# A change to a kernel

A Trainium2 kernel in raw Bass. Each change is traced through the code before it is run; then its result is given, and at the end why.

## The inputs

From the reference program:

~~~python
D_MODEL = 1024
BATCH = 1
SEQ = 512
DEPTH = 1
HEAD_DIM = 64
RWKV_HEADS = D_MODEL // HEAD_DIM
RWKV_WIDTH = RWKV_HEADS * HEAD_DIM
DECAY_LORA = 64
AAA_LORA = 64
GATE_LORA = 160
RWKV_COLS = 3 * RWKV_WIDTH + DECAY_LORA + AAA_LORA + GATE_LORA
GN_EPS = 64e-5
ATTN_PAIRS = ((128, 1), (512, 4), (2048, 16))
ATTN_GROUPS = 3
ATTN_HEADS_PER_GROUP = 4
ATTN_HEADS = ATTN_GROUPS * ATTN_HEADS_PER_GROUP
ATTN_WIDTH = ATTN_HEADS * HEAD_DIM
N_BRANCHES = 2
IN_COLS = RWKV_COLS + 3 * ATTN_WIDTH + N_BRANCHES * D_MODEL
D_FF = 2816
RMS_EPS = 1e-6
NEG_INF = -1e30
DEPTH_2 = 2
CTX_LEN = 256
GRID_W = 64
Q_BLOCK = 128
ROPE_THETA = 10000.0
EPS = 1e-6
MLA_HEADS = 6
MLA_Q_RANK = 256
MLA_KV_RANK = 128
MLA_NOPE = 64
MLA_ROPE = 32
MLA_V = 64
MLA_WIDTH = MLA_HEADS * MLA_V
GQA_HEADS = 6
GQA_KV_HEADS = 2
GQA_HEAD_DIM = 64
GQA_WIDTH = GQA_HEADS * GQA_HEAD_DIM
CONV_CH = 256
CONV_K = 31
MIX_WIDTH = MLA_WIDTH + GQA_WIDTH + CONV_CH
L_MLA_KV = 0
L_MLA_KR = L_MLA_KV + MLA_KV_RANK
def setup_inputs(seed=0):
    out = dict(first_inputs(seed))
    for name, value in second_inputs(seed + 1).items():
        if name != "x":
            out[name + "_2"] = value
    return out
def setup_inputs(seed=0):
    import zlib
    import numpy as np
    out = dict(_drawn_inputs(seed))
    spreads = {}
    factors = {'b_gate': 4.732,
     'rwkv_w2': 8.0,
     'rwkv_a0': 5.392,
     'rwkv_ln_b': 8.0,
     'attn_q_norm': 8.0,
     'attn_k_norm': 8.0,
     'ctx_2': 7.542,
     'c_ctx_2': 2.899,
     'norm_w_2': 8.0,
     'b_mod_2': 6.935,
     'mla_q_norm_2': 8.0,
     'mla_w_uq_2': 3.855,
     'mla_kv_norm_2': 8.0,
     'gqa_q_norm_2': 8.0,
     'gqa_k_norm_2': 8.0,
     'conv_dw_b_2': 8.0,
     'conv_ln_w_2': 8.0,
     'conv_ln_b_2': 8.0,
     'conv_pw_b_2': 8.0}
    for name, (base, spread) in spreads.items():
        noise = np.random.default_rng([zlib.crc32(name.encode()), seed]).standard_normal(out[name].shape)
        drawn = base * np.exp(spread * noise) if base else spread * noise
        out[name] = __import__('jax').numpy.asarray(drawn.astype(out[name].dtype))
    for name, factor in factors.items():
        out[name] = (out[name] * factor).astype(out[name].dtype)
    return out
~~~

## The kernel

This version passes the check below. Parts that the changes do not touch are left out, as marked.

~~~python
from contextlib import ExitStack
import numpy as np
import concourse.bass as bass
from concourse import mybir
F32 = mybir.dt.float32
F32R = mybir.dt.float32r
I32 = mybir.dt.int32
ACT = mybir.ActivationFunctionType
ALU = mybir.AluOpType
AX = mybir.AxisListType.X
P = 128
D = 1024
T = 512
TC = 256
TT = T + TC
KT = D // P
HD = 64
# ... lines 18 to 31 left out
AT_TILES = 6
AT_WIDTH = AT_TILES * P
BLOCKS = T // P
# ... lines 35 to 60 left out
    out, at = {}, 0
# ... lines 62 to 75 left out
COL = columns()
# ... lines 77 to 90 left out
def constant_arrays():
# ... lines 92 to 94 left out
    ones = np.ones((P, P), np.float32)
# ... lines 96 to 98 left out
    before = (s < c).astype(np.float32)
    upto = (s <= c).astype(np.float32)
    after = (s > c).astype(np.float32)
# ... lines 102 to 137 left out
class Steps:
# ... lines 139 to 143 left out
    def at(self, name, i=0):
        return self.sem, self.base + self.index[name] + 1 + i * len(self.names)
    def before(self, name, i):
        assert self.base + self.index[name] + 1 > len(self.names), "a wait below one"
# ... lines 148 to 150 left out
    def inc(self, name):
        assert self.names[self.next % len(self.names)] == name, (self.names[self.next % len(self.names)], name)
        self.next += 1
        return self.sem, 1
# ... lines 155 to 160 left out
    def enter(self, eng, mine):
        for name, (sem, count) in self.entry.items():
            if count:
                eng.wait_ge(sem, count)
        if mine != "pe" and self.b0:
            eng.wait_ge(self.k.blocks_used, self.b0)
def block_kernel(nc, xT, ctxT, vec, square, first, levels, trig, lora, wstream, outT):
    nblocks = wstream.shape[0]
    with ExitStack() as ctx:
# ... lines 170 to 183 left out
        at = [-(-nc.sbuf_base // 64) * 64]
# ... lines 185 to 188 left out
        X = fixed("X", [P, KT, T])
# ... lines 190 to 192 left out
        VEC = fixed("VEC", [P, COL["total"]])
        SQC = fixed("SQC", [P, 3 * P])
# ... lines 195 to 197 left out
        at[0] = max(at[0], shared_at + 4 * SC["total"])
        TRIG = nc.alloc_sbuf_tensor_at("TRIG", [P, SC["total"]], F32, offset=shared_at)
        EPS = fixed("EPS", [P, 2])
# ... lines 201 to 205 left out
        at[0] = -(-at[0] // 64) * 64
# ... lines 207 to 219 left out
        psum = [ctx.enter_context(nc.psum_tensor(f"psum{i}", [P, 2, 512], F32)) for i in range(4)]
        bank = [psum[i // 2][:, i % 2, :] for i in range(8)]
        two_banks = [psum[i][:, :, :].rearrange("p a n -> p (a n)") for i in range(4)]
        col = lambda name, i=0, rows=slice(0, P): VEC[rows, bass.ds(COL[name] + i, 1)]
        eye, ones, heads = SQC[:, 0:P], SQC[:, P:2 * P], SQC[:, 2 * P:3 * P]
        def round_block(act, q, i=0, nb=0):
# ... lines 226 to 228 left out
            act.activation(WHI[:, q % 2, :], RAW[:, q % 2, :], ACT.Copy).then_inc(rounded, 1)
        def tile_of(t, slot, u, m=P):
            return t[:, slot, u * P:u * P + m]
        def product(pe, out, slot, units, hi, lo, last):
            mm = None
            for n, (u, kt) in enumerate(units):
                first, end = n == 0, n == len(units) - 1
                pe.matmul(out, tile_of(WHI, slot, u), hi(kt), start=first and last[0], stop=False)
                pe.matmul(out, tile_of(WHI, slot, u), lo(kt), start=False, stop=False)
                mm = pe.matmul(out, tile_of(WLO, slot, u), hi(kt), start=False, stop=end and last[1])
# ... lines 239 to 242 left out
        def block_out(eng, q, i=0, nb=0):
            eng.wait_ge(k.blocks_used, q + 1 + i * nb)
        class Norm:
            def __init__(self, scratch, *groups):
# ... lines 247 to 274 stand in the diff
                    elif g:
# ... lines 276 to 312 stand in the diff
            return Norm((SQ4, HF, STD, RSTD), (lambda t: X[:, t, :], T, lambda t: HHI[:, t, :], lambda t: HLO[:, t, :], lambda t: col(gain, t), None))
        class FFN:
            def __init__(self, norm_col):
                self.norm = plain_norm(norm_col)
                self.up = Stage(k, 4, (), ("silu0", "hi0", "silu1", "hi1"), ("mul0", "lo0", "mul1", "lo1"), FT // 2)
# ... lines 318 to 320 left out
        HHI, HLO = fa("HHI", [P, KT, T], F32R), fa("HLO", [P, KT, T], F32R)
        after_h = fa.at
        GHI, GLO = fa("GHI", [P, FT, T], F32R), fa("GLO", [P, FT, T], F32R)
# ... lines 324 to 330 stand in the diff
            st.enter(pe, "pe")
            with pe.Fori(0, FT // 2) as i:
                for q in range(4):
# ... lines 334 to 352 left out
        def ffn_scalar(act, f):
# ... lines 354 to 356 left out
            with act.Fori(0, FT // 2) as i:
                for n in range(2):
# ... lines 359 to 364 left out
                    act.activation(GHI[:, i * 2 + n, :], GF[:, n, :], ACT.Copy).then_inc(*st.act.inc(f"hi{n}"))
# ... lines 366 to 369 left out
        def ffn_vector(dve, f):
# ... lines 371 to 373 left out
            with dve.Fori(0, FT // 2) as i:
                for n in range(2):
# ... lines 376 to 379 left out
                    dve.wait_ge(*st.act.at(f"hi{n}", i))
                    dve.tensor_tensor(GLO[:, i * 2 + n, :], GF[:, n, :], GHI[:, i * 2 + n, :].bitcast(F32), ALU.subtract)\
                       .then_inc(*st.dve.inc(f"lo{n}"))
# ... lines 383 to 391 left out
        YA = ra("YA", [P, KT, T])
# ... lines 393 to 434 left out
        pbuf_at = ra.at
        PBUF = [ra(f"PBUF{p}", [P, 3, T + 8]) for p in range(2)]
        after_pairs = ra.at
# ... lines 438 to 442 left out
        S_AT, M_AT = ([n for n, kind in enumerate(ROUND_ORDER) if kind == which] for which in "SM")
        PER_LAYER = MODS // LAYERS
        MOD_SUM = ra("MOD_SUM", [P, MODS, 2])
        ROW = 2 * P
# ... lines 447 to 486 left out
        def lora_scalar(act, st):
            st.enter(act, "act")
            act.dma_start(W3S[:, :, :], lora[:, 0:2, :]).then_inc(lora_in, 16)
            for c in range(PRO_BLOCKS):
# ... lines 491 to 495 left out
                act.activation(dst[:, 1:T + 1], bank[c % 8], ACT.Copy).then_inc(*st.act.inc(f"pb{c}"))
# ... lines 497 to 500 left out
        def lora_vector(dve, st):
# ... lines 502 to 507 left out
            dve.tensor_scalar(KA1[:, :], VEC[:, COL["k_a"]:COL["k_a"] + KT], -1.0, 1.0, ALU.mult, ALU.add).then_inc(*V.inc("ka1"))
            for c in range(LORA_BLOCKS):
                dve.wait_ge(*st.act.at(f"pb{c}"))
                dve.tensor_tensor(LDIF[:, c, :], LP[:, c, 0:T], LP[:, c, 1:T + 1], ALU.subtract).then_inc(*V.inc(f"d{c}"))
# ... lines 512 to 525 left out
        def rwkv_tensor(pe, st):
# ... lines 527 to 533 left out
            with pe.Fori(0, PAIRS // 2) as i:
                def modulation(m):
# ... lines 536 to 541 left out
                    slot, out = (st.b0 + M_AT[m]) % 2, bank[7][0:4, 0:ROW]
# ... lines 543 to 555 left out
                def streamed(q):
# ... lines 557 to 559 left out
                    slot, last = (st.b0 + b) % 2, KT - 1
# ... lines 561 to 587 left out
                def head_sums(name, p, out, src, *waits):
                    for w in waits:
                        pe.wait_ge(*w)
                    pe.matmul(out, heads, src, start=True, stop=True).then_inc(*S.inc(f"{name}_{p}"))
# ... lines 592 to 732 left out
        def rwkv_scalar(act, st):
# ... lines 734 to 736 left out
            with act.Fori(0, PAIRS // 2) as i:
                def run(name, p, out, src, func, *waits, **more):
                    for w in waits:
                        act.wait_ge(*w)
                    act.activation(out, src, func, **more).then_inc(*A.inc(f"{name}_{p}"))
                def after(b):
                    round_block(act, st.b0 + b + 2, i, LOOP_BLOCKS)
                def after_mods(*ms):
                    for m in ms:
                        after(M_AT[m])
                        if m % 2:
# ... lines 748 to 751 left out
                            act.activation(ROWS[:, :], bank[7][0:4, 0:ROW], ACT.Copy).then_inc(*A.inc(f"row{g}"))
                def raw(q):
# ... lines 754 to 756 left out
                    act.activation(PBUF[q // 3][:, q % 3, 1:T + 1], bank[6], ACT.Copy).then_inc(*A.inc(f"pb{q}"))
# ... lines 758 to 835 left out
        def rwkv_vector(dve, st):
# ... lines 837 to 843 left out
            with dve.Fori(0, PAIRS // 2) as i:
                def tt(name, out, a, b, op, *waits):
                    for w in waits:
                        dve.wait_ge(*w)
                    dve.tensor_tensor(out, a, b, op).then_inc(*V.inc(name))
# ... lines 849 to 852 left out
                def ts(name, out, a, s1, s2, op0, op1, *waits):
                    for w in waits:
                        dve.wait_ge(*w)
                    dve.tensor_scalar(out, a, s1, s2, op0, *([op1] if op1 is not None else [])).then_inc(*V.inc(name))
                def inverse(name, t, *waits):
                    for w in waits:
                        dve.wait_ge(*w)
                    dve.reciprocal(t, t).then_inc(*V.inc(name))
                def shift(c, p):
                    n, out, b = "rkv"[c], SETS[p].RKV[:, c, :], PBUF[p]
                    tt(f"d{n}_{p}", out, b[:, c, 0:T], b[:, c, 1:T + 1], ALU.subtract)
                    stt(f"{n}_{p}", out, out, col("mu_rkv", i * 6 + (p * 3 + c)), b[:, c, 1:T + 1], ALU.mult, ALU.add, V.at(f"d{n}_{p}", i))
# ... lines 865 to 952 left out
                for l in range(LAYERS):
                    ms = slice(l * PER_LAYER, (l + 1) * PER_LAYER)
                    bias = VEC[:, bass.ds(COL[f"b_mod{l}"] + i * PER_LAYER, PER_LAYER)].rearrange("p (n o) -> p n o", o=1).to_broadcast([P, PER_LAYER, 2])
# ... lines 956 to 962 left out
        YALO = place("YALO", [P, KT, T], after_h, F32R)
        att_at = Area(after_ya)
        YAHI = att_at("YAHI", [P, KT, T], F32R)
        after_yh = att_at.at
        QT, KTT = att_at("QT", [P, AT_TILES, T]), att_at("KTT", [P, AT_TILES, T])
        VT = att_at("VT", [P, AT_TILES, BLOCKS, P])
        UU, MM, DD = (att_at(n, [P, 3, T]) for n in ("UU", "MM", "DD"))
        RS = att_at("RS", [P, 2, T])
        PT = att_at("PT", [P, 4 * 2 * P])
        assert att_at.at <= pbuf_at, (att_at.at, pbuf_at)
        att_at.at = after_yh
        YBHI, YBLO = att_at("YBHI", [P, AT_TILES, T], F32R), att_at("YBLO", [P, AT_TILES, T], F32R)
        after_yb = att_at.at
        att_at.at = after_pairs
        SQA, VCH, RNA = (att_at(n, [P, 2, T]) for n in ("SQA", "VCH", "RNA"))
        att_at.at = after_pairs
        SMB = att_at("SMB", [P, 2, 4 * 2 * P])
# ... lines 980 to 985 stand in the diff
        def ordered(t, g):
            return t if g == 0 else t.rearrange("p (d i) -> p d i", d=4 if g == 1 else 16)
        ain_pe, ain_act, ain_dve = [], [], []
        for c in range(AT_TILES):
            ain_pe += [f"sum{c}q"] + ([f"vt{c - 1}"] if c else []) + [f"sum{c}k"]
            ain_act += [f"sq{c}q", f"sd{c}q", f"sq{c}k", f"sd{c}k", f"vc{c}", f"yh{c}"]
            ain_dve += ([f"vt{c - 1}"] if c else []) + [f"ri{c}q", f"n{c}q", f"ri{c}k", f"n{c}k", f"yl{c}"]
# ... lines 993 to 997 left out
        def attention_in_tensor(pe, st):
# ... lines 999 to 1009 left out
            def head_sum(c, s):
                name = f"{c}{'qk'[s]}"
                pe.wait_ge(*A.at(f"sq{name}"))
# ... lines 1013 to 1034 left out
        def attention_in_scalar(act, st):
# ... lines 1036 to 1038 left out
            def split_y(t):
                act.activation(YAHI[:, t, :], YA[:, t, :], ACT.Copy).then_inc(*A.inc(f"yh{t}"))
            for c in range(AT_TILES):
                for s in range(3):
# ... lines 1043 to 1055 left out
                    act.activation(SQA[:, s, :], projected(c, s), ACT.Square).then_inc(*A.inc(f"sq{name}"))
# ... lines 1057 to 1064 left out
        def attention_in_vector(dve, st):
            A, V, S = st.act, st.dve, st.pe
            st.enter(dve, "dve")
            def v_out(c):
                dve.wait_ge(*S.at(f"vt{c}"))
                dve.tensor_copy(VT[:, c, :, :].rearrange("p b n -> p (b n)"), bank[6 + c % 2]).then_inc(*V.inc(f"vt{c}"))
            def split_y(t):
                dve.wait_ge(*A.at(f"yh{t}"))
                dve.tensor_tensor(YALO[:, t, :], YA[:, t, :], YAHI[:, t, :].bitcast(F32), ALU.subtract).then_inc(*V.inc(f"yl{t}"))
            for c in range(AT_TILES):
                if c:
                    v_out(c - 1)
                for s, (dst, gain) in enumerate(((QT, "q_norm"), (KTT, "k_norm"))):
                    name = f"{c}{'qk'[s]}"
                    dve.wait_ge(*A.at(f"sd{name}"))
                    dve.reciprocal(RNA[:, s, :], RNA[:, s, :]).then_inc(*V.inc(f"ri{name}"))
                    dve.wait_ge(*V.at(f"ri{name}"))
                    g = c // 2
                    dve.scalar_tensor_tensor(out=ordered(dst[:, c, :], g), in0=in_order(projected(c, s), g), scalar=col(gain),
                                             in1=in_order(RNA[:, s, :], g), op0=ALU.mult, op1=ALU.mult).then_inc(*V.inc(f"n{name}"))
                split_y(c)
            v_out(AT_TILES - 1)
# ... lines 1087 to 1102 stand in the diff
            A, V, S = st.act, st.dve, st.pe
            st.enter(pe, "pe")
            def scores(u):
                c, g, h = UNITS_AT[u]
                hs = slice(h * HD, h * HD + HD)
                if u >= 2:
                    pe.wait_ge(*V.at(f"d{u - 2}"))
                for b in range(BLOCKS):
                    k0 = max(b - width(g) + 1, 0)
                    dst = two_banks[u % 2][:, (2 * b + 2 - (b + 1 - k0)) * P:(2 * b + 2) * P]
                    mm = pe.matmul(dst, QT[hs, c, b * P:(b + 1) * P], KTT[hs, c, k0 * P:(b + 1) * P], start=True, stop=True)
                mm.then_inc(*S.inc(f"sc{u}"))
            scores(0)
            for u, (c, g, h) in enumerate(UNITS_AT):
                hs = slice(h * HD, h * HD + HD)
# ... lines 1118 to 1129 left out
                for b, w in keys:
                    first = w == 1 and (width(g) == 1 or b == 0)
                    mm = pe.matmul(bank[6][hs, b * P:(b + 1) * P], VT[:, c, b + w - 1, hs], PT[:, (2 * b + w) * P:(2 * b + w + 1) * P],
# ... lines 1133 to 1136 left out
                for b in range(BLOCKS):
                    mm = pe.matmul(bank[7][hs, b * P:(b + 1) * P], MX[:, u, b:b + 1].to_broadcast([P, HD]), eye, start=True, stop=True)
                mm.then_inc(*S.inc(f"mb{u}"))
                for b in range(BLOCKS):
                    mm = pe.matmul(two_banks[u % 2][hs, b * P:(b + 1) * P], DEN[:, u, b:b + 1].to_broadcast([P, HD]), eye, start=True, stop=True)
                mm.then_inc(*S.inc(f"db{u}"))
# ... lines 1143 to 1148 stand in the diff
                if u:
                    act.wait_ge(*S.at(f"tr{u - 1}"))
                for b in range(BLOCKS):
                    cols = slice((2 * b + 2 - width(g)) * P, (2 * b + 2) * P)
                    ins = act.activation(PEX[:, cols], SMB[:, u % 2, cols], ACT.Exp, scale=HD ** -0.5, bias=NM[:, u, b:b + 1],
# ... lines 1154 to 1156 left out
                if u:
                    act.wait_ge(*S.at(f"pv{u - 1}"))
                four = lambda t: t.rearrange("p (b w n) -> p b w n", b=BLOCKS, w=2)[:, :, 2 - width(g):, :]
                if g == 0:
# ... lines 1161 to 1180 stand in the diff
            dve.memset(SMB[:, :, 0:P], NEG_INF).then_inc(*V.inc("neg"))
            dve.wait_ge(*V.at("neg"))
            mask = lambda n, w: FCC[:, FC["masks"] + n * P:FC["masks"] + (n + w) * P]
            four = lambda t: t.rearrange("p (b n) -> p b n", b=BLOCKS)
            all3 = lambda t: t.rearrange("p (o n) -> p o n", o=1).to_broadcast([P, GROUPS, T])
            def den_out(u):
# ... lines 1187 to 1219 stand in the diff
                dve.wait_ge(*S.at(f"sc{u}"))
                if u >= 2:
                    dve.wait_ge(*A.at(f"ex{u - 2}"))
                if g == 0:
                    dve.tensor_tensor(sm[:, P:2 * P], sc[:, P:2 * P], mask(1, 1), ALU.add)
                    dve.tensor_tensor(four(sm)[:, 1:, :], four(sc)[:, 1:, :], mask(0, 2).rearrange("p (o n) -> p o n", o=1)
                                      .to_broadcast([P, BLOCKS - 1, 2 * P]), ALU.add).then_inc(*V.inc(f"mk{u}"))
                else:
                    dve.tensor_tensor(four(sm)[:, :, P:], four(sc)[:, :, P:], mask(g, 1).rearrange("p (o n) -> p o n", o=1)
                                      .to_broadcast([P, BLOCKS, P]), ALU.add).then_inc(*V.inc(f"mk{u}"))
                dve.wait_ge(*V.at(f"mk{u}"))
                dve.tensor_reduce(MX[:, u, :], four(sm)[:, :, (2 - width(g)) * P:], AX, ALU.max).then_inc(*V.inc(f"mx{u}"))
                dve.wait_ge(*V.at(f"mx{u}"))
# ... lines 1233 to 1242 stand in the diff
        xc_at = (arena - 4 * KT * TC) // 64 * 64
        XC = place("XC", [P, KT, TC], xc_at)
        SIN = place("SIN", [P, T], xc_at - 4 * T)
        assert max(ma.at, upper) <= xc_at - 4 * T
        def merge_tensor(pe, st):
# ... lines 1248 to 1250 left out
            with pe.Fori(0, KT) as n:
                for q in range(4):
                    pe.wait_ge(*(A.before(f"gate{q}", n) if q < 2 else V.before(f"mul{q - 2}", n)))
                    block_ready(pe, st.b0 + q, n, 4)
                    hi, lo = ((h_hi, h_lo), (h_hi, h_lo), (lambda t: YAHI[:, t, :], lambda t: YALO[:, t, :]),
                              (lambda t: YBHI[:, t, :], lambda t: YBLO[:, t, :]))[q]
                    product(pe, bank[q], (st.b0 + q) % 2, ALLB if q == 3 else ALLK, hi, lo, WHOLE).then_inc(k.blocks_used, 1)
        def merge_scalar(act, st):
# ... lines 1259 to 1263 left out
            with act.Fori(0, KT) as n:
                for q in range(4):
                    block_out(act, st.b0 + q, n, 4)
                    round_block(act, st.b0 + q + 2, n, 4)
                    if q < 2:
                        act.wait_ge(*V.before(f"mul{q}", n))
                        act.activation(GAB[:, q, :], bank[q], ACT.Sigmoid, bias=col("b_gate", n + q * KT)).then_inc(*A.inc(f"gate{q}"))
                act.wait_ge(*V.at("sum", n))
                act.activation(MHI[:, n, :], MF[:, :], ACT.Copy).then_inc(*A.inc("hi"))
        def merge_vector(dve, st):
            A, V = st.act, st.dve
            st.enter(dve, "dve")
            with dve.Fori(0, KT) as n:
                for q in range(2):
                    block_out(dve, st.b0 + 2 + q, n, 4)
                    dve.wait_ge(*V.before("lo", n))
# ... lines 1280 to 1282 left out
                dve.tensor_tensor(MF[:, :], PAB[:, 0, :], PAB[:, 1, :], ALU.add).then_inc(*V.inc("sum"))
                dve.wait_ge(*A.at("hi", n))
                dve.tensor_tensor(MLO[:, n, :], MF[:, :], MHI[:, n, :].bitcast(F32), ALU.subtract).then_inc(*V.inc("lo"))
# ... lines 1286 to 1297 left out
        def out_vector(dve, st):
            st.enter(dve, "dve")
            with dve.Fori(0, KT // 2) as i:
                for n in range(2):
                    block_out(dve, st.b0 + n, i, 2)
                    dve.tensor_tensor(X[:, i * 2 + n, :], bank[4 + n], X[:, i * 2 + n, :], ALU.add).then_inc(*st.dve.inc(f"x{n}"))
# ... lines 1304 to 1406 left out
        CQHI, CQLO = sa("CQHI", [P, 2, TT], F32R), sa("CQLO", [P, 2, TT], F32R)
        CKHI, CKLO = sa("CKHI", [P, TT], F32R), sa("CKLO", [P, TT], F32R)
        KR = sa("KR", [P, TT])
        work_at = sa.at
# ... lines 1411 to 1417 stand in the diff
        VAM = sh("VAM", [P, KB, MLA_HEADS, HD])
        assert sh.at <= after_h2
        CHI2, CLO2 = place("CHI2", [P, 2, TT], work_at + 8 * TT, F32R), place("CLO2", [P, 2, TT], cin_at, F32R)
# ... lines 1421 to 1423 left out
        assert sw.at <= sa.at
        OT = place("OT", [P, KB, MLA_HEADS + GQA_HEADS, HD], ranks_at)
        assert ranks_at + 4 * KB * (MLA_HEADS + GQA_HEADS) * HD <= work_at
        YHI, YLO = place("YHI", [P, Y_TILES, TT], 0, F32R), place("YLO", [P, Y_TILES, TT], 4 * Y_TILES * TT, F32R)
        YF = place("YF", [P, 2, TT], work_at)
        def gain_vector(dve, L):
            st = L.gain
            st.enter(dve, "dve")
            for c in range(2):
                at = L.l * MOD_TILES + KT
                ins = dve.scalar_tensor_tensor(out=MG[:, :, c:c + 1], in0=MOD[:, at:at + KT, c:c + 1], scalar=1.0,
                                               in1=VEC[:, COL[f"norm{L.l}"]:COL[f"norm{L.l}"] + KT].rearrange("p (t o) -> p t o", o=1),
                                               op0=ALU.add, op1=ALU.mult)
            ins.then_inc(*st.dve.inc("gain"))
            dve.wait_ge(*st.dve.at("gain"))
        NORM_AT = {name: n for n, (name, _) in enumerate(Layer.NORMED)}
        SQ_SLOT = {0: 0, 1: 1, 2: 0, 4: 1, 6: 0, 7: 1, 8: 0}
# ... lines 1441 to 1447 stand in the diff
                    if f"sq{t - 2}" in A.index:
# ... lines 1449 to 1454 stand in the diff
                for s in L.win_plan().get(t, ()):
                    kind, name = s.split(" ")
                    if kind == "sum":
# ... lines 1458 to 1461 left out
                        pe.wait_ge(*A.at(f"sq{tiles_of[-1]}"))
                        for at, n, b in L.parts_of(tiles_of[0]):
                            for m, tt in enumerate(tiles_of):
                                mm = pe.matmul(bank[4 + b // 2][:, 0:n], ones if name in ("mq", "mkv") else heads,
                                               SQ2[:, SQ_SLOT[tt], at:at + n], start=m == 0, stop=m == len(tiles_of) - 1)
# ... lines 1467 to 1478 left out
        def win_scalar(act, L):
# ... lines 1480 to 1482 left out
            for t, tile in enumerate(WIN2):
# ... lines 1484 to 1495 left out
                if t in SQ_SLOT:
# ... lines 1497 to 1502 left out
                    ins.then_inc(*A.inc(f"sq{t}"))
                for s in L.win_plan().get(t, ()):
                    kind, name = s.split(" ")
                    if kind == "sum":
# ... lines 1507 to 1509 left out
                        if i >= 2:
                            prev = Layer.NORMED[i - 2][0]
                            act.wait_ge(*V.at(f"rope {prev}" if prev[0] == "g" else f"lo {prev}"))
# ... lines 1513 to 1517 left out
                        if name == "mq":
                            act.wait_ge(*V.at("f mq1"))
                            act.activation(CQHI[:, :, 0:w], RW[:, 0:2, 0:w], ACT.Copy).then_inc(*A.inc("hi mq"))
                        if name == "mkv":
                            act.wait_ge(*V.at("f mkv"))
                            act.activation(CKHI[:, 0:w], RW[:, 2, 0:w], ACT.Copy).then_inc(*A.inc("hi mkv"))
                    elif kind == "swap" and (name == "gk" or not L.last):
# ... lines 1525 to 1527 left out
                        act.activation(dst, RW[:, tile_at % 4, T:], ACT.Copy).then_inc(*A.inc(f"ctx {name}"))
        def win_vector(dve, L):
# ... lines 1530 to 1537 left out
            for t, tile in enumerate(WIN2):
                for s in L.win_plan().get(t, ()):
                    kind, name = s.split(" ")
                    if kind == "tokens" or s == "gv tokens":
                        dve.wait_ge(*S.at(s))
                        dve.tensor_copy(VAG[:, :, :, :].rearrange("p b g n -> p (b g n)"), two_banks[3][:, 0:TT]).then_inc(*V.inc(s))
# ... lines 1544 to 1548 left out
                    if kind == "sum":
                        dve.wait_ge(*A.at(f"sd {name}"))
                        dve.reciprocal(rn[:, 0:w], rn[:, 0:w]).then_inc(*V.inc(f"ri {name}"))
                        dve.wait_ge(*V.at(f"ri {name}"))
                        for m, tt in enumerate(tiles_of):
                            rw = RW[:, tt % 4, 0:w]
                            gain = col(f"mla_q{l}", m) if name == "mq" else col(f"mla_kv{l}") if name == "mkv" else col(f"gqa_{name[1]}{l}")
                            dve.scalar_tensor_tensor(out=rw, in0=rw, scalar=gain, in1=rn[:, 0:w], op0=ALU.mult, op1=ALU.mult)\
                               .then_inc(*V.inc(f"f mq{m}" if name == "mq" else f"f {name}"))
                        if name in ("mq", "mkv"):
                            src, hi, lo = ((RW[:, 0:2, 0:w], CQHI[:, :, 0:w], CQLO[:, :, 0:w]) if name == "mq" else
                                           (RW[:, 2, 0:w], CKHI[:, 0:w], CKLO[:, 0:w]))
                            dve.wait_ge(*A.at(f"hi {name}"))
                            dve.tensor_tensor(lo, src, hi.bitcast(F32), ALU.subtract).then_inc(*V.inc(f"lo {name}"))
                    else:
# ... lines 1564 to 1570 left out
                        dve.tensor_tensor(dst, dst, rn[:, 0:T], ALU.add).then_inc(*V.inc(f"rope {name}"))
                if tile == "kr":
                    lo, up = slice(0, HD), slice(HD, P)
                    trig_of = lambda s: TRIG[s, SC["kr"]:SC["kr"] + T]
                    dve.wait_ge(*A.at(f"copy{t}"))
                    dve.tensor_tensor(KR[up, 0:T], RW[lo, t % 4, 0:T], trig_of(lo), ALU.mult).then_inc(*V.inc("kr sin"))
                    dve.tensor_tensor(RW[up, t % 4, 0:T], RW[up, t % 4, 0:T], trig_of(up), ALU.mult).then_inc(*V.inc("kr cos"))
                    dve.wait_ge(*V.at("kr cos"))
                    dve.tensor_tensor(KR[up, 0:T], KR[up, 0:T], RW[up, t % 4, 0:T], ALU.add).then_inc(*V.inc("kr rope"))
# ... lines 1580 to 1608 left out
        def taps_vector(dve, L):
# ... lines 1610 to 1615 left out
            for i in range(2):
                dve.wait_ge(*V.at(f"first{i}"))
                dve.tensor_scalar(CACC[:, i, 0:span], CACC[:, i, 0:span], col(f"dw_b{l}", i), None, ALU.add).then_inc(*V.inc(f"bias{i}"))
            V = L.tap.dve
            with dve.Fori(0, CONV_K - 1) as s:
                for i in range(2):
                    dve.wait_ge(*V.before(f"tap{i}", s))
                    dve.scalar_tensor_tensor(out=CACC[:, i, 0:span], in0=CIN[:, i, bass.ds(s + 1, span)],
                                             scalar=col(f"dw_w{l}", s + (i * CONV_K + 1)), in1=CACC[:, i, 0:span],
                                             op0=ALU.mult, op1=ALU.add).then_inc(*V.inc(f"tap{i}"))
        def conv_parts(L):
            return [(0, T, 0)] if L.last else [(0, T, 0), (T, TC, T + HALO)]
        def small_tensor(pe, L):
# ... lines 1629 to 1645 left out
            for h in range(MLA_HEADS):
                idx = UQ0 + 2 * h
                slot = ready(idx)
# ... lines 1649 to 1654 left out
            for h in range(MLA_HEADS):
                idx = KN0 + h
                slot = ready(idx)
# ... lines 1658 to 1663 left out
            slot = ready(V0)
# ... lines 1665 to 1679 left out
            for name, src, b0 in (("mean", CACC, 4), ("var", SQ2, 6)):
                if name == "var":
                    pe.wait_ge(*A.at("sq"))
# ... lines 1683 to 1687 left out
            slot = ready(PW0)
            pe.wait_ge(*A.at(f"v{KB - 1}"))
            pe.wait_ge(*V.at("lo"))
# ... lines 1691 to 1697 left out
        def small_scalar(act, L):
# ... lines 1699 to 1712 left out
            for b in range(KB):
                act.wait_ge(*S.at(f"v{b}"))
                act.activation(VAM[:, b, :, :].rearrange("p h n -> p (h n)"), bank[b % 2][:, 0:nv], ACT.Copy).then_inc(*A.inc(f"v{b}"))
# ... lines 1716 to 1719 left out
            ins.then_inc(*A.inc("sq"))
# ... lines 1721 to 1725 left out
            for i in range(2):
                for at, n, place_at in cp:
                    ins = act.activation(RW[:, i, at:at + n], CACC[:, i, place_at:place_at + n], ACT.Silu,
                                         scale=col(f"cln_w{l}", i), bias=col(f"cln_b{l}", i))
                ins.then_inc(*A.inc(f"silu{i}"))
            act.wait_ge(*A.at("silu1"))
            act.activation(CHI2[:, :, 0:L.width], RW[:, 0:2, 0:L.width], ACT.Copy).then_inc(*A.inc("hi"))
# ... lines 1733 to 1738 left out
        def small_vector(dve, L):
# ... lines 1740 to 1759 left out
            dve.reciprocal(RN[:, 0, 0:L.width], RN[:, 0, 0:L.width]).then_inc(*V.inc("ri"))
            dve.wait_ge(*V.at("ri"))
# ... lines 1762 to 1765 left out
            dve.wait_ge(*A.at("hi"))
            dve.tensor_tensor(CLO2[:, :, 0:L.width], RW[:, 0:2, 0:L.width], CHI2[:, :, 0:L.width].bitcast(F32), ALU.subtract)\
               .then_inc(*V.inc("lo"))
# ... lines 1769 to 1772 left out
        def heads_tensor(pe, L):
# ... lines 1774 to 1777 left out
            with pe.Fori(0, st.times) as i:
                def scores(u):
# ... lines 1780 to 1782 left out
                    for at, w in ((0, T), (T, TC)):
                        if qb >= BLOCKS and not at:
                            continue
                        hs = slice(a * HD, a * HD + HD)
# ... lines 1787 to 1984 left out
        def _(sp):
# ... lines 1986 to 1997 left out
            if stop:
# ... lines 1999 to 2002 left out
                dst, src = {"rwkv": lambda: (outT, YA[:, :, :]), "att": lambda: (outT[:, 0:6, :], (YBLO if "lo" in DEBUG else YBHI)[:, :, :].bitcast(F32)), "L0ctx": lambda: (outT[:, :, 0:TC], XC[:, :, :])}.get(stop, lambda: (outT, X[:, :, :]))()
# ... lines 2004 to 2100 left out
            dve.tensor_tensor(CHL[:, :, 2:4], CS[:, :, :], CHL[:, :, 0:2].bitcast(F32), ALU.subtract).then_inc(*cond.dve.inc("lo"))
# ... lines 2102 to 2131 left out
DEBUG = ""
# ... lines 2133 to 2189 left out
        for u, part in enumerate(parts[m:m + UNITS]):
# ... lines 2191 to 2275 left out
    ins = [nc.dram_tensor(f"in_{name}", v.shape, mybir.dt.from_np(v.dtype), kind="ExternalInput").ap() for name, v in arrays.items()]
# ... lines 2277 to 2280 left out
~~~

## The check

Each version is built for the chip and then run in the instruction-level simulator with its race detector on. The run must end, and the outputs must be finite and agree with the reference within bounds. A version can fail by a data race, a semaphore race, a deadlock, NaN or inf, wrong values, a read of memory that it has not written, or a refusal by the build. The simulator fills memory that was never written with NaN and refuses most reads of bytes that still belong to an earlier tile. The race detector takes semaphore waits and drains, with what follows from them, as order. Queue order serves between TensorE's matmuls and transposes, except in the row-tile case below; on another engine it does not order a compute instruction's write after an earlier compute instruction's read, whatever the distance. It also counts as data races, when nothing orders them, two engines on one PSUM bank and 32-partition quadrant, reads included; two matmuls from different row tiles of one tiling mode into one bank and quadrant; and two Pool instructions in which different Q7 cores both read or both write the same 16 partitions, the cores being counted from each operand's start partition. A wait on an engine's compute instruction covers its earlier compute instructions. Most reads of SBUF or PSUM bytes last written under another tensor's name are refused, padding included.

## Change 1, to the kernel above

~~~diff
--- before.py
+++ after.py
@@ -247,28 +247,27 @@
                 self.groups = groups
                 self.sq4, self.hf, self.std, self.rstd = scratch
                 pe, act, dve = [], [], []
-                for g, (*_, shift) in enumerate(groups):
-                    scaled = lambda t: [f"h{g}_{t}"] + ([f"s{g}_{t}"] if shift else [])
+                for g in range(len(groups)):
                     pe += [f"sum{g}_{t}" for t in range(KT)]
-                    act += [f"sq{g}_{t}" for t in range(KT)] + [f"std{g}"] + [f"hi{g}_{t}" for t in range(KT)]
-                    dve += [f"rstd{g}"] + scaled(0) + scaled(1)
+                    act += [f"sq{g}_{t}" for t in range(KT)] + [f"std{g}"]
+                for g in range(len(groups)):
+                    act += [f"hi{g}_{t}" for t in range(KT)]
+                    dve += [f"rstd{g}", f"h{g}_0", f"h{g}_1"]
                     for t in range(KT):
-                        dve += [f"lo{g}_{t}"] + (scaled(t + 2) if t + 2 < KT else [])
+                        dve += [f"lo{g}_{t}"] + ([f"h{g}_{t + 2}"] if t + 2 < KT else [])
                 self.st = Stage(k, 0, pe, act, dve)
         def norm_tensor(pe, nm):
             st = nm.st
             st.enter(pe, "pe")
             for g, (x, n, *_) in enumerate(nm.groups):
-                if g:
-                    pe.wait_ge(*st.act.at(f"std{g - 1}"))
                 for t in range(KT):
                     pe.wait_ge(*st.act.at(f"sq{g}_{t}"))
-                    pe.matmul(bank[7][:, 0:n], ones, nm.sq4[:, t % 4, 0:n], start=t == 0, stop=t == KT - 1)\
+                    pe.matmul(bank[7 - g][:, 0:n], ones, nm.sq4[:, t % 4, 0:n], start=t == 0, stop=t == KT - 1)\
                       .then_inc(*st.pe.inc(f"sum{g}_{t}"))
         def norm_scalar(act, nm):
             st = nm.st
             st.enter(act, "act")
-            for g, (x, n, hi, lo, gain, shift) in enumerate(nm.groups):
+            for g, (x, n, *_) in enumerate(nm.groups):
                 for t in range(KT):
                     if t >= 4:
                         act.wait_ge(*st.pe.at(f"sum{g}_{t - 4}"))
@@ -276,37 +275,41 @@
                         act.wait_ge(*st.pe.at(f"sum{g - 1}_{t + 4}"))
                     act.activation(nm.sq4[:, t % 4, 0:n], x(t), ACT.Square).then_inc(*st.act.inc(f"sq{g}_{t}"))
                 act.wait_ge(*st.pe.at(f"sum{g}_{KT - 1}"))
-                if g:
-                    act.wait_ge(*st.dve.at(f"rstd{g - 1}"))
-                act.activation(nm.std[:, 0:n], bank[7][:, 0:n], ACT.Sqrt, scale=1.0 / D, bias=EPS[:, 0:1])\
+                act.activation(nm.std[:, g, 0:n], bank[7 - g][:, 0:n], ACT.Sqrt, scale=1.0 / D, bias=EPS[:, 0:1])\
                    .then_inc(*st.act.inc(f"std{g}"))
+            for g, (x, n, hi, lo, gain, shift) in enumerate(nm.groups):
                 for t in range(KT):
-                    act.wait_ge(*st.dve.at(f"s{g}_{t}" if shift else f"h{g}_{t}"))
-                    act.activation(hi(t), nm.hf[:, t % 4, 0:n], ACT.Copy).then_inc(*st.act.inc(f"hi{g}_{t}"))
+                    act.wait_ge(*st.dve.at(f"h{g}_{t}"))
+                    src = nm.hf[:, t % 4, 0:n]
+                    if shift:
+                        ins = act.activation(hi(t), src, ACT.Identity, bias=shift(t))
+                    else:
+                        ins = act.activation(hi(t), src, ACT.Copy)
+                    ins.then_inc(*st.act.inc(f"hi{g}_{t}"))
         def norm_vector(dve, nm):
             st = nm.st
             st.enter(dve, "dve")
             for g, (x, n, hi, lo, gain, shift) in enumerate(nm.groups):
                 dve.wait_ge(*st.act.at(f"std{g}"))
-                dve.reciprocal(nm.rstd[:, 0:n], nm.std[:, 0:n]).then_inc(*st.dve.inc(f"rstd{g}"))
+                dve.reciprocal(nm.rstd[:, g, 0:n], nm.std[:, g, 0:n]).then_inc(*st.dve.inc(f"rstd{g}"))
                 dve.wait_ge(*st.dve.at(f"rstd{g}"))
                 def scaled(t):
-                    slot = nm.hf[:, t % 4, 0:n]
                     if t >= 4:
                         dve.wait_ge(*st.dve.at(f"lo{g}_{t - 4}"))
                     elif g:
                         dve.wait_ge(*st.dve.at(f"lo{g - 1}_{t + 4}"))
-                    dve.scalar_tensor_tensor(out=slot, in0=x(t), scalar=gain(t), in1=nm.rstd[:, 0:n], op0=ALU.mult,
+                    dve.scalar_tensor_tensor(out=nm.hf[:, t % 4, 0:n], in0=x(t), scalar=gain(t), in1=nm.rstd[:, g, 0:n], op0=ALU.mult,
                                              op1=ALU.mult).then_inc(*st.dve.inc(f"h{g}_{t}"))
-                    if shift:
-                        dve.wait_ge(*st.dve.at(f"h{g}_{t}"))
-                        dve.tensor_scalar(slot, slot, shift(t), None, ALU.add).then_inc(*st.dve.inc(f"s{g}_{t}"))
                 scaled(0)
                 scaled(1)
                 for t in range(KT):
                     dve.wait_ge(*st.act.at(f"hi{g}_{t}"))
-                    dve.tensor_tensor(lo(t), nm.hf[:, t % 4, 0:n], hi(t).bitcast(F32), ALU.subtract)\
-                       .then_inc(*st.dve.inc(f"lo{g}_{t}"))
+                    src, high = nm.hf[:, t % 4, 0:n], hi(t).bitcast(F32)
+                    if shift:
+                        ins = dve.scalar_tensor_tensor(out=lo(t), in0=src, scalar=shift(t), in1=high, op0=ALU.add, op1=ALU.subtract)
+                    else:
+                        ins = dve.tensor_tensor(lo(t), src, high, ALU.subtract)
+                    ins.then_inc(*st.dve.inc(f"lo{g}_{t}"))
                     if t + 2 < KT:
                         scaled(t + 2)
         def plain_norm(gain):
@@ -324,7 +327,7 @@
         SILU, GF = fa("SILU", [P, 2, T]), fa("GF", [P, 2, T])
         upper = fa.at
         na = Area(after_h)
-        SQ4, HF, STD, RSTD = na("SQ4", [P, 4, T]), na("HF", [P, 4, T]), na("STD", [P, T]), na("RSTD", [P, T])
+        SQ4, HF, STD, RSTD = na("SQ4", [P, 4, T]), na("HF", [P, 4, T]), na("STD", [P, 1, T]), na("RSTD", [P, 1, T])
         def ffn_tensor(pe, f):
             norm_tensor(pe, f.norm)
             st = f.up
@@ -980,6 +983,9 @@
         PEX = att_at("PEX", [P, 4 * 2 * P])
         MX, NM, DEN = (att_at(n, [P, 4 * AT_TILES, BLOCKS]) for n in ("MX", "NM", "DEN"))
         GROUPS = 3
+        first_tiles = lambda t: t.rearrange("p (g h) n -> p g h n", h=2)[:, :, 0, :]
+        PARTS = [(UU[:, :, :], MM[:, :, :], DD[:, :, :]),
+                 (first_tiles(KTT[:, :, :]), first_tiles(VT[:, :, :, :].rearrange("p c b n -> p c (b n)")), first_tiles(QT[:, :, :]))]
         UNITS_AT = [(2 * g + hp, g, h) for hp in range(2) for g in range(GROUPS) for h in range(2)]
         def in_order(t, g):
             return t if g == 0 else t.rearrange("p (i d) -> p d i", d=4 if g == 1 else 16)
@@ -1087,16 +1093,15 @@
             for t in range(AT_TILES, KT):
                 split_y(t)
         NU = len(UNITS_AT)
+        COMBINE = (("max0", "max", "sub"), ("de", "s0", "s1"), ("ri", "al"), ("y",), ("lo",))
         att_pe, att_act, att_dve = ["sc0"], [], ["neg"]
         for u in range(NU):
             att_pe += ([f"sc{u + 1}"] if u + 1 < NU else []) + [f"tr{u}", f"pv{u}", f"mb{u}", f"db{u}"]
             att_act += [f"ex{u}", f"pt{u}", f"u{u}", f"m{u}"]
             att_dve += [f"mk{u}", f"mx{u}", f"nm{u}"] + ([f"d{u - 1}"] if u else [])
-            if u % 6 == 0 and u:
-                att_dve += [f"{n}{u // 6 - 1}" for n in ("max0", "max", "sub", "de", "s0", "s1", "ri", "al", "y", "lo")]
-            if u % 6 == 5:
-                att_act += [f"e{u // 6}", f"hi{u // 6}"]
-        att_dve += [f"d{NU - 1}"] + [f"{n}1" for n in ("max0", "max", "sub", "de", "s0", "s1", "ri", "al", "y", "lo")]
+            att_dve += [f"{n}0" for n in COMBINE[u - NU // 2]] if 0 <= u - NU // 2 < len(COMBINE) else []
+            att_act += {NU // 2: ["e0"], NU // 2 + 3: ["hi0"], NU - 1: ["e1", "hi1"]}.get(u, [])
+        att_dve += [f"d{NU - 1}"] + [f"{n}1" for names in COMBINE for n in names]
         def width(g):
             return 2 if g == 0 else 1
         def attention_tensor(pe, st):
@@ -1143,6 +1148,15 @@
         def attention_scalar(act, st):
             A, V, S = st.act, st.dve, st.pe
             st.enter(act, "act")
+            def weights(hp):
+                mm = PARTS[hp][1]
+                act.wait_ge(*V.at(f"sub{hp}"))
+                act.activation(mm, mm, ACT.Exp, scale=HD ** -0.5).then_inc(*A.inc(f"e{hp}"))
+            def high(hp):
+                act.wait_ge(*V.at(f"y{hp}"))
+                for g in range(GROUPS):
+                    ins = act.activation(YBHI[:, 2 * g + hp, :], PARTS[hp][0][:, g, :], ACT.Copy)
+                ins.then_inc(*A.inc(f"hi{hp}"))
             for u, (c, g, h) in enumerate(UNITS_AT):
                 hs = slice(h * HD, h * HD + HD)
                 act.wait_ge(*V.at(f"nm{u}"))
@@ -1161,20 +1175,16 @@
                     act.activation(PT[:, P:], two_banks[2][:, P:], ACT.Copy).then_inc(*A.inc(f"pt{u}"))
                 else:
                     act.activation(four(PT[:, :]), four(two_banks[2]), ACT.Copy).then_inc(*A.inc(f"pt{u}"))
-                if u == 6:
-                    act.wait_ge(*V.at("lo0"))
                 act.wait_ge(*S.at(f"pv{u}"))
-                act.activation(in_order(UU[hs, g, :], g), ordered(bank[6][hs, :], g), ACT.Copy).then_inc(*A.inc(f"u{u}"))
+                act.activation(in_order(PARTS[c % 2][0][hs, g, :], g), ordered(bank[6][hs, :], g), ACT.Copy).then_inc(*A.inc(f"u{u}"))
                 act.wait_ge(*S.at(f"mb{u}"))
-                act.activation(in_order(MM[hs, g, :], g), ordered(bank[7][hs, :], g), ACT.Copy).then_inc(*A.inc(f"m{u}"))
-                if u % 6 == 5:
-                    hp = u // 6
-                    act.wait_ge(*V.at(f"sub{hp}"))
-                    act.activation(MM[:, :, :], MM[:, :, :], ACT.Exp, scale=HD ** -0.5).then_inc(*A.inc(f"e{hp}"))
-                    act.wait_ge(*V.at(f"y{hp}"))
-                    for g2 in range(GROUPS):
-                        ins = act.activation(YBHI[:, 2 * g2 + hp, :], UU[:, g2, :], ACT.Copy)
-                    ins.then_inc(*A.inc(f"hi{hp}"))
+                act.activation(in_order(PARTS[c % 2][1][hs, g, :], g), ordered(bank[7][hs, :], g), ACT.Copy).then_inc(*A.inc(f"m{u}"))
+                if u == NU // 2:
+                    weights(0)
+                if u == NU // 2 + 3:
+                    high(0)
+            weights(1)
+            high(1)
         def attention_vector(dve, st):
             A, V, S = st.act, st.dve, st.pe
             st.enter(dve, "dve")
@@ -1187,33 +1197,39 @@
                 c, g, h = UNITS_AT[u]
                 hs = slice(h * HD, h * HD + HD)
                 dve.wait_ge(*S.at(f"db{u}"))
-                dve.tensor_copy(in_order(DD[hs, g, :], g), ordered(two_banks[u % 2][hs, 0:T], g)).then_inc(*V.inc(f"d{u}"))
-            def combine(hp):
+                dve.tensor_copy(in_order(PARTS[c % 2][2][hs, g, :], g), ordered(two_banks[u % 2][hs, 0:T], g)).then_inc(*V.inc(f"d{u}"))
+            def combine(hp, part):
+                uu, mm, dd = PARTS[hp]
                 tt = lambda name, out, a, b, op: dve.tensor_tensor(out, a, b, op).then_inc(*V.inc(f"{name}{hp}"))
                 after = lambda name: dve.wait_ge(*V.at(f"{name}{hp}"))
-                dve.wait_ge(*A.at(f"m{hp * 6 + 5}"))
-                dve.wait_ge(*V.at(f"d{hp * 6 + 5}"))
-                tt("max0", RS[:, 0, :], MM[:, 0, :], MM[:, 1, :], ALU.max)
-                after("max0")
-                tt("max", RS[:, 1, :], RS[:, 0, :], MM[:, 2, :], ALU.max)
-                after("max")
-                tt("sub", MM[:, :, :], MM[:, :, :], all3(RS[:, 1, :]), ALU.subtract)
-                dve.wait_ge(*A.at(f"e{hp}"))
-                tt("de", DD[:, :, :], DD[:, :, :], MM[:, :, :], ALU.mult)
-                after("de")
-                tt("s0", RS[:, 0, :], DD[:, 0, :], DD[:, 1, :], ALU.add)
-                after("s0")
-                tt("s1", RS[:, 1, :], RS[:, 0, :], DD[:, 2, :], ALU.add)
-                after("s1")
-                dve.reciprocal(RS[:, 0, :], RS[:, 1, :]).then_inc(*V.inc(f"ri{hp}"))
-                after("ri")
-                tt("al", MM[:, :, :], MM[:, :, :], all3(RS[:, 0, :]), ALU.mult)
-                after("al")
-                tt("y", UU[:, :, :], UU[:, :, :], MM[:, :, :], ALU.mult)
-                dve.wait_ge(*A.at(f"hi{hp}"))
-                for g in range(GROUPS):
-                    ins = dve.tensor_tensor(YBLO[:, 2 * g + hp, :], UU[:, g, :], YBHI[:, 2 * g + hp, :].bitcast(F32), ALU.subtract)
-                ins.then_inc(*V.inc(f"lo{hp}"))
+                if part == 0:
+                    dve.wait_ge(*A.at(f"m{hp * 6 + 5}"))
+                    dve.wait_ge(*V.at(f"d{hp * 6 + 5}"))
+                    tt("max0", RS[:, 0, :], mm[:, 0, :], mm[:, 1, :], ALU.max)
+                    after("max0")
+                    tt("max", RS[:, 1, :], RS[:, 0, :], mm[:, 2, :], ALU.max)
+                    after("max")
+                    tt("sub", mm, mm, all3(RS[:, 1, :]), ALU.subtract)
+                elif part == 1:
+                    dve.wait_ge(*A.at(f"e{hp}"))
+                    tt("de", dd, dd, mm, ALU.mult)
+                    after("de")
+                    tt("s0", RS[:, 0, :], dd[:, 0, :], dd[:, 1, :], ALU.add)
+                    after("s0")
+                    tt("s1", RS[:, 1, :], RS[:, 0, :], dd[:, 2, :], ALU.add)
+                elif part == 2:
+                    after("s1")
+                    dve.reciprocal(RS[:, 0, :], RS[:, 1, :]).then_inc(*V.inc(f"ri{hp}"))
+                    after("ri")
+                    tt("al", mm, mm, all3(RS[:, 0, :]), ALU.mult)
+                elif part == 3:
+                    after("al")
+                    tt("y", uu, uu, mm, ALU.mult)
+                else:
+                    dve.wait_ge(*A.at(f"hi{hp}"))
+                    for g in range(GROUPS):
+                        ins = dve.tensor_tensor(YBLO[:, 2 * g + hp, :], uu[:, g, :], YBHI[:, 2 * g + hp, :].bitcast(F32), ALU.subtract)
+                    ins.then_inc(*V.inc(f"lo{hp}"))
             for u, (c, g, h) in enumerate(UNITS_AT):
                 sm = SMB[:, u % 2, :]
                 sc = two_banks[u % 2]
@@ -1233,10 +1249,11 @@
                 dve.tensor_scalar(NM[:, u, :], MX[:, u, :], -HD ** -0.5, None, ALU.mult).then_inc(*V.inc(f"nm{u}"))
                 if u:
                     den_out(u - 1)
-                if u % 6 == 0 and u:
-                    combine(u // 6 - 1)
+                if 0 <= u - NU // 2 < len(COMBINE):
+                    combine(0, u - NU // 2)
             den_out(NU - 1)
-            combine(1)
+            for part in range(len(COMBINE)):
+                combine(1, part)
         ma = Area(after_yb)
         MHI, MLO = ma("MHI", [P, KT, T], F32R), ma("MLO", [P, KT, T], F32R)
         GAB, PAB, MF = ma("GAB", [P, 2, T]), ma("PAB", [P, 2, T]), ma("MF", [P, T])
@@ -1411,7 +1428,7 @@
         RW, SQ2, RN = sa("RW", [P, 4, TT]), sa("SQ2", [P, 2, TT]), sa("RN", [P, 2, TT])
         assert sa.at <= xc_at - 4 * T, (sa.at, xc_at)
         sn = Area(gates_at)
-        SQ4B, HFB, STDB, RSTDB = sn("SQ4B", [P, 4, T]), sn("HFB", [P, 4, T]), sn("STDB", [P, T]), sn("RSTDB", [P, T])
+        SQ4B, HFB, STDB, RSTDB = sn("SQ4B", [P, 4, T]), sn("HFB", [P, 4, T]), sn("STDB", [P, 2, T]), sn("RSTDB", [P, 2, T])
         assert sn.at <= cin_at
         sh = Area(0)
         KAM, QAM = sh("KAM", [P, MLA_HEADS, TT]), sh("QAM", [P, MLA_HEADS, TT])
@@ -1441,7 +1458,7 @@
         def win_tensor(pe, L):
             st = L.win
             A, V, S = st.act, st.dve, st.pe
-            st.enter(pe, "pe")
+            pe.wait_ge(*L.norm.st.dve.at(f"lo0_{KT - 1}"))
             for t in range(len(WIN2)):
                 if t >= 2:
                     pe.wait_ge(*A.at(f"copy{t - 2}"))
@@ -1449,6 +1466,8 @@
                         pe.wait_ge(*A.at(f"sq{t - 2}"))
                 block_ready(pe, st.b0 + t)
                 for at, n, b in L.parts_of(t):
+                    if at:
+                        pe.wait_ge(*L.norm.st.dve.at(f"lo1_{KT - 1}"))
                     mm = product(pe, bank[b][:, 0:n], (st.b0 + t) % 2, ALLK, lambda u: H2HI[:, u, at:at + n],
                                  lambda u: H2LO[:, u, at:at + n], WHOLE)
                 mm.then_inc(k.blocks_used, 1)
~~~

### Trace

1. Hunks in order.
 - Norm plan and PE: step lists reordered; group g sums into `bank[7 - g]`; the PE wait on `std{g-1}` is gone.
 - Norm ACT and DVE: all squares and stds now precede all his; STD and RSTD are indexed by g; the shift moves into the Identity bias and into the lo subtraction.
 - FFN scratch: `STD`, `RSTD` become [P, 1, T].
 - Attention scratch: `PARTS` adds a second set made of tiles 0, 2, 4 of KTT, VT and QT.
 - Attention plan: combine(0) is split into five parts over u = 6..10; e0 moves to u = 6 and hi0 to u = 9.
 - Attention ACT and DVE: unit results go to `PARTS[c % 2]`; the wait on `lo0` at u == 6 is removed.
 - `STDB`, `RSTDB` become [P, 2, T].
 - win_tensor: `st.enter` becomes a wait on `lo0_7`, plus one on `lo1_7` where `at` is nonzero.

2. Norm step lists. ACT plans sq0_0..7, std0, sq1_0..7, std1, hi0_0..7, hi1_0..7, and the code issues exactly that. DVE plans rstd0, h0_0, h0_1, lo0_0, h0_2, ..., lo0_7, then group 1; the code agrees. Is there a cycle? DVE waits for hi0_0, which stands after std1 on ACT; std1 needs only PE sums, and those need only squares. sq1_0 waits for sum0_4. No cycle.

3. Norm memory. Can sum1_0 touch a bank that std0 is reading? It writes bank 6 while std0 reads bank 7. HF slot 0 in group 1 is written after a wait on `lo0_4`, and lo0_4 itself followed a wait on hi0_4, so both readers are covered. STD is written at index g by std{g} and read by rstd{g}. Numerically hi is the rounded src+shift and lo is (src+shift)-hi, the same quantity as before. The bias is a per-partition operand, which the Trainium skill's page on ScalarE activation LUTs allows.

4. Norm space. STDB and RSTDB grow by 2 KiB each, 4 KiB together, under `assert sn.at <= cin_at`. The lines that set `gates_at` and `cin_at` are left out, so the total cannot be formed.

5. win_tensor. Does the missing enter expose banks 6 and 7? lo0_7 waits for hi0_7, and hi0_7 stands after std1 on ACT, so both PSUM reads are covered. H2HI and H2LO columns from 0 are covered by lo0_7; columns from T are read after lo1_7. `block_ready` is kept for the weights. This closes on the printed lines.

6. Attention plan. At u = 6, DVE runs den_out(5), then part 0, which waits for m5 and d5 and issues max0, max and sub. ACT at u = 6 issues m6 and then waits for sub0; no wait points backwards. Part 1 at u = 7 waits for e0. At u = 9 part 3 issues y0 and ACT then issues hi0. At u = 10 part 4 waits for hi0 and issues lo0. The plan's names match; no deadlock.

7. Are the bytes of PARTS[1] dead when first written? Units 0..5 use c = 0, 0, 2, 2, 4, 4; units 6..11 use c = 1, 1, 3, 3, 5, 5. u6 writes KTT tile 0 after pv6, and PE has by then finished sc5 and every earlier score. m6 writes VT tile 0 after mb6, later than pv5. d6 writes QT tile 0 after db6. Scores 6..11 read only tiles 1, 3, 5. Against the attention operands themselves the reuse holds.

8. Who else lives in those bytes? After `after_yh = att_at.at`, QT and KTT are allocated, each [P, 6, T], 12288 bytes per partition. Later `att_at.at = after_yh` and `YBHI, YBLO = att_at("YBHI", [P, AT_TILES, T], F32R), ...` start at the same place with the same sizes. So YBHI tile n is QT tile n and YBLO tile n is KTT tile n. In the old code UU, MM and DD lay elsewhere, so hi0 on YBHI tiles 0, 2, 4 only covered dead QT tiles. Now `YBHI[:, 2 * g + hp, :]` with hp = 0 writes QT tiles 0, 2, 4, which are PARTS[1]'s dd.

9. Orders around hi0. ACT issues hi0 at u = 9, after m9 and a wait on y0. DVE at u = 9 issues den_out(8), then y0, so d6, d7, d8 precede hi0 and are overwritten by it. At u = 10 DVE waits for sc10, ex8, mk10 and mx10, issues nm10, and then in den_out(9) waits for db9 and issues d9. d9 has c = 3, g = 1, h = 1: it writes QT tile 2, rows 64..127. DVE's wait on `hi0` comes only afterwards, in combine(0, 4). Could another wait of d9 imply hi0? sc10 and db9 are PE steps of units 10 and 9, while ACT reaches ex10 only after hi0. The printed waits on unit 9's results reach ACT's work up to that unit, not hi0. In the other direction, hi0 waits for y0, which DVE issued before d9. Neither is ordered with the other: two engines write the same SBUF bytes.

10. A second place of the same kind. lo0, on DVE after hi0, writes YBLO tiles 0, 2, 4 = KTT tiles 0, 2, 4, PARTS[1]'s uu. lo0 waits for hi0, which precedes u10 in the ACT queue; u10 has no wait on lo0, since the old `act.wait_ge(*V.at("lo0"))` is gone. PE's pv10 follows pt10 and ex10, and ex10 needs nm10, which DVE issued before lo0. This pair is unordered too.

11. Later consequences. combine(1) part 1 reads QT tile 0 as dd, whose bytes hi0 last wrote under the name YBHI, and y1 reads KTT tile 0 last written as YBLO. Those would be refused reads on any order, but they come after u = 11, later than the clash at u = 9/10.

12. Weighing. The norm and win changes close where their lines are printed. The PARTS[1] overlay of YBHI and YBLO does not. The unordered pair d9 / hi0 is in the code on every schedule and is met first; the foreign-name reads and lost denominators follow. The forecast is a data race in attention's second half.

Verdict before the run: it fails with a data race (chance of passing: 3 in 100).

### Result

The version failed with a data race.

~~~text
RaceCondition: Single-core race (core 0)
WRITE(QT_152) without proper synchronization with prior op WRITE(YBHI_160) which is Activation instruction #610, but this WRITE is only synchronized with Activation instructions through #606.
Prior Instruction I-8128 : ACT Activation out=[dt.float32r@YBHI_160_set+1024:[[3072, 128], [1, 512]]] in=[dt.float32@UU_155_set+512:[[1536, 128], [1, 512]], 0, 1, 0] func=ActivationFunctionType.Copy 
Current Instruction I-10560 : DVE TensorCopy wait:S[tensor_steps]>=429 out=[dt.float32@QT_152_set+197632:[[3072, 64], [1, 4], [4, 128]]] in=[dt.float32@psum1_set+65536:[[1024, 64], [1, 512]]]  update:S[vector_steps]++1
~~~

## Trying a fix

Steps 8 and 9 found it: offset 1024 of `YBHI_160` is tile 2, and 197632 of `QT_152` is 64 * 3072 + 1024, row 64 of that tile, written by d9 against hi0. Steps 10 and 11 need the same cure: both splits of half 0 must follow half 1's last use of the overlay.

~~~diff
--- before.py
+++ after.py
@@ -986,5 +986,5 @@
         first_tiles = lambda t: t.rearrange("p (g h) n -> p g h n", h=2)[:, :, 0, :]
         PARTS = [(UU[:, :, :], MM[:, :, :], DD[:, :, :]),
-                 (first_tiles(KTT[:, :, :]), first_tiles(VT[:, :, :, :].rearrange("p c b n -> p c (b n)")), first_tiles(QT[:, :, :]))]
+                 (first_tiles(VT[:, :, :, :].rearrange("p c b n -> p c (b n)")), first_tiles(KTT[:, :, :]), first_tiles(QT[:, :, :]))]
         UNITS_AT = [(2 * g + hp, g, h) for hp in range(2) for g in range(GROUPS) for h in range(2)]
         def in_order(t, g):
@@ -1094,5 +1094,5 @@
                 split_y(t)
         NU = len(UNITS_AT)
-        COMBINE = (("max0", "max", "sub"), ("de", "s0", "s1"), ("ri", "al"), ("y",), ("lo",))
+        COMBINE = (("max0", "max", "sub"), ("de", "s0", "s1"), ("ri", "al"), ("y",))
         att_pe, att_act, att_dve = ["sc0"], [], ["neg"]
         for u in range(NU):
@@ -1101,6 +1101,6 @@
             att_dve += [f"mk{u}", f"mx{u}", f"nm{u}"] + ([f"d{u - 1}"] if u else [])
             att_dve += [f"{n}0" for n in COMBINE[u - NU // 2]] if 0 <= u - NU // 2 < len(COMBINE) else []
-            att_act += {NU // 2: ["e0"], NU // 2 + 3: ["hi0"], NU - 1: ["e1", "hi1"]}.get(u, [])
-        att_dve += [f"d{NU - 1}"] + [f"{n}1" for names in COMBINE for n in names]
+            att_act += {NU // 2: ["e0"], NU - 1: ["e1", "hi0", "hi1"]}.get(u, [])
+        att_dve += [f"d{NU - 1}"] + [f"{n}1" for names in COMBINE for n in names] + ["lo0", "lo1"]
         def width(g):
             return 2 if g == 0 else 1
@@ -1154,5 +1154,5 @@
                 act.activation(mm, mm, ACT.Exp, scale=HD ** -0.5).then_inc(*A.inc(f"e{hp}"))
             def high(hp):
-                act.wait_ge(*V.at(f"y{hp}"))
+                act.wait_ge(*V.at("y1"))
                 for g in range(GROUPS):
                     ins = act.activation(YBHI[:, 2 * g + hp, :], PARTS[hp][0][:, g, :], ACT.Copy)
@@ -1182,7 +1182,6 @@
                 if u == NU // 2:
                     weights(0)
-                if u == NU // 2 + 3:
-                    high(0)
             weights(1)
+            high(0)
             high(1)
         def attention_vector(dve, st):
@@ -1255,4 +1254,6 @@
             for part in range(len(COMBINE)):
                 combine(1, part)
+            for hp in range(2):
+                combine(hp, len(COMBINE))
         ma = Area(after_yb)
         MHI, MLO = ma("MHI", [P, KT, T], F32R), ma("MLO", [P, KT, T], F32R)
~~~

hi0 now follows y1, hence every use of `dd` in QT; lo0 follows hi0, hence every use of `mm` in KTT. The second `uu` moves to VT, which YBHI and YBLO do not cover, so lo1 still finds it. No space is added, and plan and code list e1, hi0, hi1 and y1, lo0, lo1 alike. The risks are left-out waits in attention and a fault in the later norm or win stages that this race hid. Chance of passing: 80 in 100.

The patched version passed the check.

The run confirms the placement and the new order together; the norm, win and attention hunks were not tested alone, and it was not run on a chip. The patch cures the fault. It gives up overlapping hi0 and lo0 with units 9 and 10, while e0 through y0 stay overlapped. hi0 needs only s1 of half 1 for `QT`; y1 serves lo0. "must follow" holds only while scratch lies on `YBHI` and `YBLO` tiles.

## Why change 1 failed

The rule is the message's: two writes of the same bytes by different engines need a semaphore order, whatever names the bytes carry. Before the change `UU`, `MM` and `DD` lay outside `YBHI` and `YBLO`, so hi0 and lo0 covered only dead `QT` and `KTT` tiles.

A chip would be harmed (not run): the Trainium skill's big-picture page says that engines synchronize only through semaphores, and hi0 also overwrites the denominators of d6, d7 and d8, in every order of d9 and hi0.

The trace in hindsight. Steps 8 and 9 decided it, naming the exact pair, and they hold. Step 4 rested on left-out lines and said so. Step 5 closed "on the printed lines", although what `enter` waited for and `parts_of` are left out; step 9 likewise leaned on left-out PE lines for what db9 covers, and the message bears it out. The patched version keeps the norm and win code, which settles both doubts of steps 4 and 5 for the check. The clash of step 10 and the foreign-name reads of step 11 are gone from it as well, since both splits of half 0 come after the last use of the scratch tiles under them.

To carry over. When a change reuses a dead tensor's tiles as scratch, check every other name placed on those bytes by a reset allocator such as `att_at.at = after_yh`, and order the writes through each name against the reads and writes through the others, not only against the tensor's former readers. An order between the writes alone is not enough: a write must also come after the last read of the values that it overwrites, as `hi0` must come after `s1` of half 1.
